# Rescheduling of the MLP helper work on the Scalar and Vector queues: seven-product weight differences, operand sums, residual word splits and square sums

A Trainium2 kernel in raw Bass, reviewed for correctness before it was run.

## The reference

~~~python
import math
import jax, jax.numpy as jnp
from jax import lax
import numpy as np
D_MODEL = 2048
BATCH = 1
SEQ = 256
DEPTH = 2
CHUNK = 64
N_A = max(1, DEPTH // 2)
N_B = DEPTH - N_A
EPS = 1e-6
PLE_DIM = 256
D_FF = 4 * D_MODEL
SSM_EXPAND = 2
D_INNER = SSM_EXPAND * D_MODEL
SSM_HEADDIM = 64
SSM_HEADS = D_INNER // SSM_HEADDIM
SSM_GROUPS = 8
SSM_STATE = 128
CONV_W = 4
GN = SSM_GROUPS * SSM_STATE
CONV_DIM = D_INNER + 2 * GN
IN_PROJ_DIM = D_INNER + CONV_DIM + SSM_HEADS
MLA_HEADS = 16
QK_NOPE = 128
QK_ROPE = 64
QK_HEAD = QK_NOPE + QK_ROPE
V_HEAD = 128
Q_LORA = 512
KV_LORA = 512
ROPE_THETA = 10000.0
Q_BLOCK = 128
kernel_name = 'yoco_mamba2_mla_hybrid'
def rmsnorm(x, g):
    xf = x.astype(jnp.float32)
    y = xf * lax.rsqrt(jnp.mean(xf * xf, axis=-1, keepdims=True) + EPS)
    return (y * g.astype(jnp.float32)).astype(x.dtype)
def rope(x, positions):
    half = x.shape[-1] // 2
    freqs = ROPE_THETA ** (-jnp.arange(half, dtype=jnp.float32) / half)
    ang = positions.astype(jnp.float32)[..., None] * freqs
    ang = ang.reshape(ang.shape[:2] + (1,) * (x.ndim - 3) + (half,))
    cos, sin = jnp.cos(ang), jnp.sin(ang)
    xf = x.astype(jnp.float32)
    x1, x2 = xf[..., :half], xf[..., half:]
    return jnp.concatenate([x1 * cos - x2 * sin, x2 * cos + x1 * sin], axis=-1).astype(x.dtype)
def causal_depthwise_conv(u, w, b):
    out = lax.conv_general_dilated(
        u, w[:, None, :].astype(u.dtype), window_strides=(1,), padding=[(CONV_W - 1, 0)],
        dimension_numbers=('NWC', 'WIO', 'NWC'), feature_group_count=u.shape[-1])
    return out + b.astype(u.dtype)
def ssd_chunked_scan(x, a, bm, cm):
    bsz, s, h, p = x.shape
    g, n = bm.shape[-2:]
    hg = h // g
    nc = s // CHUNK
    x = x.reshape(bsz, nc, CHUNK, g, hg, p)
    a = a.reshape(bsz, nc, CHUNK, g, hg).transpose(0, 1, 3, 4, 2)
    bm = bm.reshape(bsz, nc, CHUNK, g, n)
    cm = cm.reshape(bsz, nc, CHUNK, g, n)
    a_cs = jnp.cumsum(a, axis=-1)
    causal = jnp.tril(jnp.ones((CHUNK, CHUNK), dtype=bool))
    seg = a_cs[..., :, None] - a_cs[..., None, :]
    decay = jnp.exp(jnp.where(causal, seg, -jnp.inf))
    cb = jnp.einsum('bclgn,bcsgn->bcgls', cm, bm)
    y_diag = jnp.einsum('bcgls,bcghls,bcsghp->bclghp', cb, decay, x)
    decay_states = jnp.exp(a_cs[..., -1:] - a_cs)
    states = jnp.einsum('bclgn,bcghl,bclghp->bcghpn', bm, decay_states, x)
    chunk_decay = jnp.exp(a_cs[..., -1])
    def step(carry, inp):
        st, dec = inp
        return carry * dec[..., None, None] + st, carry
    init = jnp.zeros((bsz, g, hg, p, n), dtype=x.dtype)
    _, prev_states = lax.scan(step, init, (jnp.moveaxis(states, 1, 0), jnp.moveaxis(chunk_decay, 1, 0)))
    prev_states = jnp.moveaxis(prev_states, 0, 1)
    y_off = jnp.einsum('bclgn,bcghpn,bcghl->bclghp', cm, prev_states, jnp.exp(a_cs))
    return (y_diag + y_off).reshape(bsz, s, h, p)
def mamba2_mixer(hn, w_in, conv_w, conv_b, dt_bias, a_log, d_skip, norm_g, w_out):
    bsz, s, _ = hn.shape
    zxbcdt = hn @ w_in
    z = zxbcdt[..., :D_INNER]
    xbc = zxbcdt[..., D_INNER:D_INNER + CONV_DIM]
    dt = zxbcdt[..., D_INNER + CONV_DIM:]
    xbc = jax.nn.silu(causal_depthwise_conv(xbc, conv_w, conv_b))
    xs = xbc[..., :D_INNER].reshape(bsz, s, SSM_HEADS, SSM_HEADDIM).astype(jnp.float32)
    bm = xbc[..., D_INNER:D_INNER + GN].reshape(bsz, s, SSM_GROUPS, SSM_STATE).astype(jnp.float32)
    cm = xbc[..., D_INNER + GN:].reshape(bsz, s, SSM_GROUPS, SSM_STATE).astype(jnp.float32)
    dt = jax.nn.softplus(dt.astype(jnp.float32) + dt_bias.astype(jnp.float32))
    a = -jnp.exp(a_log.astype(jnp.float32))
    y = ssd_chunked_scan(xs * dt[..., None], dt * a, bm, cm)
    y = y + d_skip.astype(jnp.float32)[:, None] * xs
    y = y.reshape(bsz, s, D_INNER) * jax.nn.silu(z.astype(jnp.float32))
    y = rmsnorm(y.reshape(bsz, s, SSM_GROUPS, D_INNER // SSM_GROUPS),
                norm_g.reshape(SSM_GROUPS, D_INNER // SSM_GROUPS)).reshape(bsz, s, D_INNER)
    return y.astype(hn.dtype) @ w_out
def mla_shared_kv(h, kv_in_norm, w_dkv, ckv_norm, w_kr, w_uk, w_uv, k_nope_norm, k_rope_norm, positions):
    bsz, s, _ = h.shape
    hn = rmsnorm(h, kv_in_norm)
    c_kv = rmsnorm(hn @ w_dkv, ckv_norm)
    k_rope = rope(rmsnorm(hn @ w_kr, k_rope_norm), positions)
    k_nope = rmsnorm((c_kv @ w_uk).reshape(bsz, s, MLA_HEADS, QK_NOPE), k_nope_norm)
    v = (c_kv @ w_uv).reshape(bsz, s, MLA_HEADS, V_HEAD)
    return k_nope, k_rope, v
def chunk_causal_attention(q_nope, q_rope, k_nope, k_rope, v):
    bsz, s, h, _ = q_nope.shape
    nb = s // Q_BLOCK
    scale = QK_HEAD ** -0.5
    qn = jnp.moveaxis(q_nope.reshape(bsz, nb, Q_BLOCK, h, QK_NOPE), 1, 0)
    qr = jnp.moveaxis(q_rope.reshape(bsz, nb, Q_BLOCK, h, QK_ROPE), 1, 0)
    key_chunk = jnp.arange(s) // CHUNK
    def one_block(args):
        i, qn_b, qr_b = args
        sc = (jnp.einsum('bqhd,bkhd->bhqk', qn_b, k_nope)
              + jnp.einsum('bqhr,bkr->bhqk', qr_b, k_rope)).astype(jnp.float32) * scale
        q_chunk = (i * Q_BLOCK + jnp.arange(Q_BLOCK)) // CHUNK
        mask = key_chunk[None, :] <= q_chunk[:, None]
        probs = jax.nn.softmax(jnp.where(mask, sc, -jnp.inf), axis=-1)
        return jnp.einsum('bhqk,bkhd->bqhd', probs.astype(v.dtype), v)
    out = lax.map(one_block, (jnp.arange(nb), qn, qr))
    return jnp.moveaxis(out, 0, 1).reshape(bsz, s, h * V_HEAD)
def mla_mixer(hn, w_dq, cq_norm, w_uq, q_nope_norm, q_rope_norm, w_o, k_nope, k_rope, v, positions):
    bsz, s, _ = hn.shape
    c_q = rmsnorm(hn @ w_dq, cq_norm)
    q = (c_q @ w_uq).reshape(bsz, s, MLA_HEADS, QK_HEAD)
    q_nope = rmsnorm(q[..., :QK_NOPE], q_nope_norm)
    q_rope = rope(rmsnorm(q[..., QK_NOPE:], q_rope_norm), positions)
    return chunk_causal_attention(q_nope, q_rope, k_nope, k_rope, v) @ w_o
def sq_relu_mlp(hn, w1, w2):
    return jnp.square(jax.nn.relu(hn @ w1)) @ w2
def per_layer_input(h, p_i, g, w_gate, w_proj):
    gate = jax.nn.sigmoid(rmsnorm(h, g) @ w_gate)
    return h + gate * (p_i @ w_proj)
def setup_inputs(seed: int = 0) -> dict:
    key = jax.random.key(seed)
    keys = list(jax.random.split(key, 48))
    f32 = jnp.float32
    def nk():
        return keys.pop()
    def nrm(shape, fan_in, scale=1.0):
        return jax.random.normal(nk(), shape, f32) * (scale * fan_in ** -0.5)
    def gain(shape):
        return 1.0 + 0.05 * jax.random.normal(nk(), shape, f32)
    out_s = (2.0 * DEPTH) ** -0.5
    x = jax.random.normal(nk(), (BATCH, SEQ, D_MODEL), f32)
    p = jax.random.normal(nk(), (DEPTH, BATCH, SEQ, PLE_DIM), f32)
    positions = jnp.tile(jnp.arange(SEQ, dtype=jnp.int32)[None, :], (BATCH, 1))
    dt = jnp.exp(jax.random.uniform(nk(), (N_A, SSM_HEADS), f32, math.log(1e-3), math.log(1e-1)))
    return {
        'x': x,
        'p': p,
        'positions': positions,
        'ln_mix': gain((DEPTH, D_MODEL)),
        'ln_mlp': gain((DEPTH, D_MODEL)),
        'mlp_w1': nrm((DEPTH, D_MODEL, D_FF), D_MODEL),
        'mlp_w2': nrm((DEPTH, D_FF, D_MODEL), D_FF, out_s),
        'ple_norm': gain((DEPTH, D_MODEL)),
        'ple_gate_w': nrm((DEPTH, D_MODEL, D_MODEL), D_MODEL),
        'ple_proj_w': nrm((DEPTH, PLE_DIM, D_MODEL), PLE_DIM, out_s),
        'ssm_in_w': nrm((N_A, D_MODEL, IN_PROJ_DIM), D_MODEL),
        'ssm_conv_w': nrm((N_A, CONV_W, CONV_DIM), CONV_W),
        'ssm_conv_b': 0.02 * jax.random.normal(nk(), (N_A, CONV_DIM), f32),
        'ssm_dt_bias': dt + jnp.log(-jnp.expm1(-dt)),
        'ssm_a_log': jnp.log(jax.random.uniform(nk(), (N_A, SSM_HEADS), f32, 1.0, 16.0)),
        'ssm_d': gain((N_A, SSM_HEADS)),
        'ssm_norm': gain((N_A, D_INNER)),
        'ssm_out_w': nrm((N_A, D_INNER, D_MODEL), D_INNER, out_s),
        'kv_in_norm': gain((D_MODEL,)),
        'w_dkv': nrm((D_MODEL, KV_LORA), D_MODEL),
        'ckv_norm': gain((KV_LORA,)),
        'w_kr': nrm((D_MODEL, QK_ROPE), D_MODEL),
        'w_uk': nrm((KV_LORA, MLA_HEADS * QK_NOPE), KV_LORA),
        'w_uv': nrm((KV_LORA, MLA_HEADS * V_HEAD), KV_LORA),
        'k_nope_norm': gain((QK_NOPE,)),
        'k_rope_norm': gain((QK_ROPE,)),
        'w_dq': nrm((N_B, D_MODEL, Q_LORA), D_MODEL),
        'cq_norm': gain((N_B, Q_LORA)),
        'w_uq': nrm((N_B, Q_LORA, MLA_HEADS * QK_HEAD), Q_LORA),
        'q_nope_norm': gain((N_B, QK_NOPE)),
        'q_rope_norm': gain((N_B, QK_ROPE)),
        'mla_out_w': nrm((N_B, MLA_HEADS * V_HEAD, D_MODEL), MLA_HEADS * V_HEAD, out_s),
    }
def reference(x, p, positions, ln_mix, ln_mlp, mlp_w1, mlp_w2, ple_norm, ple_gate_w, ple_proj_w,
              ssm_in_w, ssm_conv_w, ssm_conv_b, ssm_dt_bias, ssm_a_log, ssm_d, ssm_norm, ssm_out_w,
              kv_in_norm, w_dkv, ckv_norm, w_kr, w_uk, w_uv, k_nope_norm, k_rope_norm,
              w_dq, cq_norm, w_uq, q_nope_norm, q_rope_norm, mla_out_w):
    h = x
    shared = None
    for i in range(DEPTH):
        hn = rmsnorm(h, ln_mix[i])
        if i < N_A:
            j = i
            h = h + mamba2_mixer(hn, ssm_in_w[j], ssm_conv_w[j], ssm_conv_b[j], ssm_dt_bias[j],
                                 ssm_a_log[j], ssm_d[j], ssm_norm[j], ssm_out_w[j])
        else:
            j = i - N_A
            if shared is None:
                shared = mla_shared_kv(h, kv_in_norm, w_dkv, ckv_norm, w_kr, w_uk, w_uv,
                                       k_nope_norm, k_rope_norm, positions)
            k_nope, k_rope, v = shared
            h = h + mla_mixer(hn, w_dq[j], cq_norm[j], w_uq[j], q_nope_norm[j], q_rope_norm[j],
                              mla_out_w[j], k_nope, k_rope, v, positions)
        h = h + sq_relu_mlp(rmsnorm(h, ln_mlp[i]), mlp_w1[i], mlp_w2[i])
        h = per_layer_input(h, p[i], ple_norm[i], ple_gate_w[i], ple_proj_w[i])
    return h
_drawn_inputs = setup_inputs
def setup_inputs(seed=0):
    import zlib
    import numpy as np
    out = dict(_drawn_inputs(seed))
    spreads = {}
    factors = {'ple_norm': 8.0,
     'ssm_conv_b': 4.566,
     'ssm_d': 3.398,
     'kv_in_norm': 8.0,
     'ckv_norm': 8.0,
     'k_nope_norm': 8.0,
     'k_rope_norm': 8.0,
     'cq_norm': 8.0,
     'q_nope_norm': 8.0,
     'q_rope_norm': 8.0}
    for name, (base, spread) in spreads.items():
        noise = np.random.default_rng([zlib.crc32(name.encode()), seed]).standard_normal(out[name].shape)
        drawn = base * np.exp(spread * noise) if base else spread * noise
        out[name] = __import__('jax').numpy.asarray(drawn.astype(out[name].dtype))
    for name, factor in factors.items():
        out[name] = (out[name] * factor).astype(out[name].dtype)
    return out
~~~

## The kernel before

This version passed the check below.

Parts that the change does not touch are left out, as marked.

~~~python
import math
from contextlib import ExitStack
from itertools import chain
import numpy as np
import concourse.bass as bass
from concourse import mybir
F32, F32R, BF16, I32, U16 = mybir.dt.float32, mybir.dt.float32r, mybir.dt.bfloat16, mybir.dt.int32, mybir.dt.uint16
ALU, ACT, AX = mybir.AluOpType, mybir.ActivationFunctionType, mybir.AxisListType
P = 128
TOK, NT = 256, 2
D = 2048
KT = D // P
D_FF = 4 * D
PLE = 256
EPS = 1e-6
D_INNER, HEADS, HDIM, GROUPS, STATE, CONV_W = 2 * D, 64, 64, 8, 128, 4
GW = D_INNER // GROUPS
GH = HEADS // GROUPS
GN = GROUPS * STATE
CONV_TILES = (D_INNER + 2 * GN) // P
COL_Z, COL_X, COL_B = 0, D_INNER, 2 * D_INNER
COL_DT = 2 * D_INNER + 2 * GN
MH, NOPE, ROPE, VH, LORA = 16, 128, 64, 128, 512
QH = NOPE + ROPE
HALF = ROPE // 2
QUADS, QUAD = 4, 4
THETA = 10000.0
SCALE = float(QH) ** -0.5
NB = D // 512
RAW, SPL = 8, 4
MASKED = -1e30
RUN_IN = 10, 3, 6
FIRST_NEED = {0: 1, 1: 2, 2: 3, 4: 4, 6: 5}
TINY = 1e-30
CHUNK = 64
SCRATCH = 9216
Q2 = QUAD * QH - 512
STAT = 80
SHORT = {3, 4, 11, 12, 19, 20, 31, 32}
PI_IN = 3.1415925
HADDS = 2 * (4 * NB + NB) + (GROUPS + 3) * NB + 1
LAST_PIECES = (0, 0, 512), (1, 0, 512)
DOWN_FIRST = [(n, k) for ks in (range(6), range(6, 8)) for n in range(2) for k in ks]
UP_FIRST = [(j, k) for blk in range(4) for j in range(2) for k in (2 * blk, 2 * blk + 1)]
UP_TURNS = (10, 12), (6, 8, 12)
SEVENS = 2, 5
SEVEN_TICKS = [sum(4 if m in SEVENS else 2 for m in range(n)) for n in range(KT // 2 + 1)]
BLOCKS = (4, 3, 3, 3, 3, 2)
X_PAIR, Z_PAIR = "BABABB", "ABABAA"
# ... lines 50 to 53 left out
OUT_ROUNDS = [out_blocks(r) for r in range(GROUPS - 2)]
OUT_TAIL = [[(first + m, pairs[m % 2]) for m in range(n)] for first, n, pairs in ((18, 6, "AB"), (24, 4, "BA"), (28, 4, "BA"))]
V_MIX, V_MLP, V_PLE, V_KVIN, V_CKV, V_CQ, V_KN, V_QN = 0, 32, 64, 96, 112, 116, 120, 121
V_CONV = 128
V_SSM = 384
V_ROWS = (V_QN + 1, P, (CONV_W + 1) * CONV_TILES - P, D_INNER // P)
DT, DA, NCS, WGT, SKIP = 0, 2, 4, 6, 8
CS = DA
class Walk:
# ... lines 63 to 67 left out
    def tick(self, name):
        k = self.k.get(name, 0)
        self.k[name] = k + 1
        return k
    def now(self, name, less=0):
        return self.at(name, self.k.get(name, 0) - less)
    def lands(self, g):
# ... lines 75 to 80 left out
def trunk_kernel(nc, x, p, positions, ln_mix, ln_mlp, mlp_w1, mlp_w2, ple_norm, ple_gate_w, ple_proj_w,
# ... lines 82 to 85 left out
    with ctx:
        def sb(name, shape, dt=F32):
            return ctx.enter_context(nc.sbuf_tensor(name, shape, dt))
        def sem(name):
            return ctx.enter_context(nc.semaphore(name))
        NH = NT * QUAD
# ... lines 92 to 181 left out
        acc_a, acc_b = [ctx.enter_context(nc.psum_tensor(f"acc_{n}", [P, 2, 512], F32)) for n in "ab"]
        bank = [acc_a[:, 0], acc_a[:, 1], acc_b[:, 0], acc_b[:, 1]]
        tp = ctx.enter_context(nc.psum_tensor("tp", [P, 4, TOK], F32))
        mid_both = ctx.enter_context(nc.psum_tensor("mid", [P, 2, 512], F32))
# ... lines 186 to 195 left out
        cs_dram = nc.dram_tensor("cumulative", (NT, HEADS * P), F32, kind="Internal").ap()
# ... lines 197 to 205 left out
        S = {n: sem(n) for n in (
# ... lines 207 to 311 left out
        def _(sp):
# ... lines 313 to 344 left out
            def last_lag():
                if w.tick("turned"):
                    sp.wait_ge(S["Tyt"], w.now("turned") - 1)
                else:
                    sp.wait_ge(S["cs_out"], 16 * NT)
# ... lines 350 to 492 left out
        def _(pool):
            w = Walk(pool)
            def own(ins):
                ins.then_inc(S["po"], 1)
                w.tick("po")
                pool.wait_ge(S["po"], w.now("po"))
            values = (-0.5, EPS, 1.0 / D, 1.0 / LORA, 1.0 / NOPE, 1.0 / ROPE)
            for n, v in enumerate(values):
# ... lines 501 to 546 left out
            def stream_root(n):
                pool.wait_ge(S["sums"], (n + 1) * NB)
                s = ssq[:, n]
                own(pool.tensor_tensor(s[:, :, 0:2], s[:, :, 0:2], s[:, :, 2:4], ALU.add))
# ... lines 551 to 602 left out
        def _(act):
# ... lines 604 to 639 left out
            def pair_unit(jobs=None):
# ... lines 641 to 644 left out
                for m in range(KT // 2):
# ... lines 646 to 657 left out
                    else:
                        for k in range(2):
                            split()
                            after(tick + k)
            def sums_hi(n):
                def job(before=None):
                    act.wait_ge(S["ss"], w.tick("ss") + 1)
                    act.activation(xs_both[:, n, 0], r_sb[:, 1], ACT.Copy).then_inc(S["xh"], 1)
                return job
# ... lines 667 to 673 left out
            def take(dst, pair, signal, func=ACT.Copy, n=None, late=0, root=None):
# ... lines 675 to 681 left out
                return job
            def act_hi(dst, src=None, event=None):
                def job(before=None):
                    name = event or "tm"
# ... lines 686 to 690 left out
            def squares(src, dst, signal):
# ... lines 692 to 697 left out
                last.then_inc(S[signal], 1)
            def sums(n, blk, event="hadd"):
                def job(before=None):
                    if event == "hadd":
# ... lines 702 to 706 left out
            def join_up(before=None):
                n = w.tick("tr")
                turned = turned_of_two[n % 2]
                act.wait_ge(s_turned[n % 2], 32 * (n // 2 + 1))
                act.wait_ge(S["sq"], w.now("sq"))
                act.activation(joined.rearrange("p f n -> p (f n)").bitcast(U16).rearrange("p (n s) -> p s n", s=2),
                               turned.rearrange("p s f n -> p s (f n)"), ACT.Copy).then_inc(S["jn"], 1)
            def words_of(blk, ahead=1):
                def job(before=None):
                    n = w.tick("wd")
                    words = words_of_two[n % 2]
                    act.wait_ge(S["hadd"], w.now("hadd") + ahead)
                    if n > 1:
                        act.wait_ge(S["jn"], n - 1)
# ... lines 721 to 752 left out
            def row_words_out(before=None):
                act.wait_ge(S["rjn"], w.tick("rwd"))
                act.wait_ge(S["xr"], w.now("xr"))
                for t in range(NT):
                    last = act.activation(row_words[:, t], r_sb[:, t].bitcast(U16).rearrange("p (n s) -> p s n", s=2),
# ... lines 758 to 769 left out
            def conv_silu(dst, src=None):
                def job(before=None):
                    act.wait_ge(S["cv"], w.at("cv", w.tick("cv") + 1))
                    w.tick("si")
                    act.activation(dst, tmp[:, :, :] if src is None else src, ACT.Silu).then_inc(S["si"], 1)
                return job
            def x_silu(before=None):
# ... lines 777 to 809 left out
            def y_hi(slot):
                def job(before=None):
                    act.wait_ge(S["Tyt"], w.at("Tyt", w.tick("Tyt") + 1))
                    act.wait_ge(S["gg"], w.now("Tyt"))
                    w.tick("ahi")
                    for j in range(4):
# ... lines 816 to 825 left out
            def first_hi(blk):
                return act_hi(tiles(xa, blk), first_tmp[blk])
            def half_hi(m):
                return act_hi(xa[0][:, 2 * m:2 * m + 2], tmp[:, 2 * m:2 * m + 2])
            unit({0: [half_hi(0)], 1: [half_hi(1), x_sums(0)], 2: [first_hi(1), x_sums(1)], 3: [first_hi(2)],
                  4: [x_sums(2), first_hi(3)], 5: [x_sums(3)]})
# ... lines 832 to 843 left out
            for r in range(GROUPS - 2):
                z_before = ("A" + Z_PAIR)[r]
                if r == 0:
                    unit({0: [y_hi(0)], 3: [gate_z(z_before)], 4: [exponents(0)], 5: [exponents(1)], 6: [x_silu]})
                elif BLOCKS[r] == 3:
                    unit({3: [gate_z(z_before)], 4: [exponents(0)], 5: [exponents(1)]}, halves=6)
                else:
# ... lines 851 to 855 left out
            w.skip("hadd", 4 * (GROUPS - 1))
            unit({7: [sums(1, 0), act_hi(tiles(xa, 0))]})
            def mlp(layer, pp, first):
                n = 1 + 3 * layer
# ... lines 860 to 881 left out
                def up_hi(j):
                    return act_hi(tiles(ya, j), q_t, "sq")
                one, two = (pp[0], "M"), (pp[1], "T")
                unit(first, halves=16)
                for q in range(4):
                    if q:
                        pair_unit({18: [first_shared(two[0])]})
                        unit({3: [unzip_sums(0)], 4: [unzip_sums(1)], 6: [join_up], 7: [up_hi(0)]})
                    else:
                        unit({1: [unzip(0, one, 2)], 3: [unzip(1, one)], 5: [join_up], 6: [up_hi(0)]})
                    unit({1 if q else 0: [join_up], 2: [up_hi(1)], 3: [unzip(2, two)], 5: [sums_hi(0)], 7: [join_up]})
                    pair_unit({1: [up_hi(2)], 3: [unzip(3, two)], 4: [sums_hi(1)], 8: [join_up], 9: [up_hi(3)],
                               18: [first_shared(two[0])]})
                    if q < 3:
                        pair_unit({18: [first_shared(one[0])]})
                w.skip("hadd", 3 * NB)
                act.dma_start(p_sb, p[layer, 0].rearrange("(t p) n -> p t n", p=P)).then_inc(S["pin"], 16)
                w.skip("jn", 4 * 4 + 2 + layer)
                w.skip("tr", 2)
                unit({3: [words_of(0), sums(n + 1, 0)], 7: [act_hi(tiles(xa, 0)), words_of(1), sums(n + 1, 1)]})
                unit({1: [act_hi(pt[0][:, :, :], tp[:, 0:2, :], "Tp")],
                      5: [act_hi(tiles(xa, 1)), words_of(2), sums(n + 1, 2)]})
            def gates(layer, pp):
                n = 2 + 3 * layer
                def product(j):
                    return take(lambda t: prj[:, t, c512(512 * j)], (pp[0], "M", pp[1], "M")[j], "pj", late=j + 1)
                def gate(j):
                    take_gate = take(lambda t: r_sb[:, t], pp[j % 2], "gs", ACT.Sigmoid, n)
                    def job(before):
                        if layer and j:
                            act.wait_ge(S["hadd"], w.at("hadd", w.tick("hadd") + 1))
                        take_gate(before)
                    return job
                def own_before(job, back):
                    return lambda before: job(before - back)
                unit({2: [act_hi(tiles(xa, 2))], 3: [product(0)]}, halves=4)
                unit({0: [own_before(product(1), 4)], 1: [own_before(product(2), 4), words_of(3), sums(n, 3)],
                      2: [own_before(product(3), 4)], 6: [act_hi(tiles(xa, 3))]}, halves=16)
                act.wait_ge(S["rs"], n + 1)
                w.skip("tr", 2)
                if layer == 0:
                    w.skip("tr", 3)
                    w.skip("jn", NB)
                    w.skip("Th", NB + 3)
                    unit({1: [own_before(gate(0), 2)], 3: [words_of(0), sums(n + 1, 0)], 4: [gate(1)],
                          6: [words_of(1), sums(n + 1, 1)]})
                    unit({0: [act_hi(tiles(ya, 0), joined, "jn")], 3: [act_hi(tiles(ya, 1), joined, "jn"), gate(2)],
                          5: [words_of(2), sums(n + 1, 2)]})
                    unit({2: [act_hi(tiles(ya, 2), joined, "jn")], 3: [gate(3)],
                          6: [sums(n + 1, 3), act_hi(tiles(ya, 3), tp[:, :, :], "Th")]}, gains=V_MIX + 16)
                else:
                    unit({1: [own_before(gate(0), 2)], 4: [gate(1)]})
                    unit({3: [gate(2)]})
                    act.wait_ge(S["hadd"], w.at("hadd", w.tick("hadd") + 1))
                    for m, (t, a, b) in enumerate(LAST_PIECES):
                        act.wait_ge(S["fin"], m + 1)
                        act.activation(r_sb[:, t, a:b], acc[pp[1]][t][:, a:b], ACT.Sigmoid, scale=rstd[:, n, t:t + 1])\
                            .then_inc(S["gs"], 1)
            mlp(0, "BA", {1: [act_hi(tiles(xa, 1))], 2: [words_of(2, 2)], 4: [words_of(3, 3), sums_hi(2)], 6: [sums(1, 1)],
                          7: [act_hi(tiles(xa, 2))], 8: [sums_hi(3)], 9: [sums(1, 2)], 10: [act_hi(tiles(xa, 3))],
                          12: [sums(1, 3)]})
            gates(0, "AB")
            def take_c(dst, pair, col):
                def job(before):
                    act.wait_ge(S["rs"], 4)
                    if pair:
                        take(dst, pair, "ev", n=3)(before)
                        act.wait_ge(S["ev"], w.now("ev"))
                    else:
                        act.wait_ge(S["Tn"], 2)
                        for t in range(NT):
                            last = act.activation(dst(t), tbank[:, t * ROPE:(t + 1) * ROPE], ACT.Copy,
                                                  scale=rstd[:, 3, t:t + 1])
                        last.then_inc(S["kt"], 1)
                        act.wait_ge(S["kt"], 1)
                    squares(dst, lambda t: small[:, col + t:col + t + 1], "csq")
                return job
            def kr_hi(before):
# ... lines 960 to 968 left out
            unit({1: [lambda before: take_c(lambda t: r_sb[:, t], "M", 0)(before - 1)],
                  3: [take_narrow(krow_t, "A", 0)], 4: [take_c(lambda t: kr_tm[:, t], None, 4)],
                  5: [act_hi(tiles(xa, 0))], 7: [kr_hi]}, gains=V_KVIN)
            start = w.k["G"] - 1
            def splits(n):
                for _ in range(n):
                    split(Q2 if w.k["G"] - start in SHORT else 512)
            def squared(dst, src, sums_read, scale=1.0):
                act.wait_ge(S["ev"], w.now("ev"))
                if sums_read:
                    act.wait_ge(S["st"], sums_read)
# ... lines 980 to 996 left out
            def copied(dst, gain):
                act.wait_ge(S["Tq"], w.at("Tq", w.tick("Tq") + 1))
                w.tick("qt")
                act.activation(dst, tp[:, :, :], ACT.Copy, scale=gain).then_inc(S["qt"], 1)
            def q_copy():
                copied(q_t, vt[:, V_QN:V_QN + 1])
# ... lines 1003 to 1134 left out
            out_hi(3, 0)
            splits(1)
            prob_copy()
            splits(1)
            exps(3)
            splits(1)
            out_hi(3, 1)
            splits(1)
            prob_copy()
            splits(1)
            out_hi(3, 2)
            splits(1)
            prob_copy()
            splits(1)
            out_hi(3, 3)
            w.skip("hadd", 2 * NB)
            unit({4: [act_hi(tiles(xa, 0)), sums(4, 0)], 5: [words_of(1, 1)]}, halves=7)
            mlp(1, "AB", {0: [words_of(2, 2)], 3: [act_hi(tiles(xa, 1))], 4: [words_of(3, 3)],
                          5: [sums_hi(2)], 6: [act_hi(tiles(xa, 2))], 7: [sums_hi(3)], 8: [sums(4, 1)],
                          9: [act_hi(tiles(xa, 3))], 10: [sums(4, 2)], 12: [sums(4, 3)]})
            gates(1, "BA")
        @block.vector
        def _(dve):
            w = Walk(dve)
            def own(ins):
                ins.then_inc(S["dv"], 1)
                w.tick("dv")
                dve.wait_ge(S["dv"], w.now("dv"))
            def on(event, n=None):
                dve.wait_ge(S[event], w.at(event, w.tick(event) + 1))
            def signal(ins, event):
                w.tick(event)
                ins.then_inc(S[event], 1)
            def rest(cols=512):
                g = w.tick("G")
                w.land(g)
                dve.wait_ge(S["hi"], w.at("G", g + 1))
                dve.tensor_tensor(w_lo[:, g % SPL, :, 0:cols], raw[:, g % RAW, :, 0:cols],
                                  w_hi[:, g % SPL, :, 0:cols].bitcast(F32), ALU.subtract).then_inc(S["lo"], 1)
            def rest_narrow():
                g = w.tick("G")
                w.land(g)
                dve.wait_ge(S["hi"], w.at("G", g + 1))
                v = narrow_split(g % SPL)
                dve.tensor_tensor(v[:, :, 1], narrow(raw[:, g % RAW]), v[:, :, 0].bitcast(F32), ALU.subtract)\
                    .then_inc(S["lo"], 1)
            def rest_gained(col):
# ... lines 1182 to 1184 left out
                for k in range(2):
                    last = dve.scalar_tensor_tensor(w_lo[:, g % SPL, k], raw[:, g % RAW, k], vt[:, col + k:col + k + 1],
                                                    w_hi[:, g % SPL, k].bitcast(F32), ALU.mult, ALU.subtract)
                last.then_inc(S["lo"], 1)
            def unit(jobs=None, halves=8, cols=512, gains=None):
# ... lines 1190 to 1197 left out
            def rest_made(cols=512):
                g = w.tick("G")
                dve.wait_ge(S["hi"], w.at("G", g + 1))
                if cols == 512:
                    dve.tensor_tensor(w_lo[:, g % SPL], raw[:, g % RAW], w_hi[:, g % SPL].bitcast(F32), ALU.subtract)\
                        .then_inc(S["lo"], 1)
                else:
                    dve.tensor_tensor(w_lo[:, g % SPL, 0], raw[:, g % RAW, 0], w_hi[:, g % SPL, 0].bitcast(F32),
                                      ALU.subtract).then_inc(S["lo"], 1)
            def pair_unit(jobs=None):
                before = w.k["G"]
                made = [before + SEVEN_TICKS[m] for m in SEVENS]
                def first_differences(g):
                    for n in (g, g + 1):
                        dve.wait_ge(s_raw[n % RAW], w.lands(n))
                    a, b, into = g % RAW, (g + 1) % RAW, raw[:, (g + 2) % RAW]
                    if a < b:
                        last = dve.tensor_tensor(into, raw[:, a:b + 1, 1], raw[:, a], ALU.subtract)
                    else:
                        dve.tensor_tensor(into[:, 0], raw[:, a, 1], raw[:, a, 0], ALU.subtract)
                        last = dve.tensor_tensor(into[:, 1], raw[:, b, 1], raw[:, a, 1], ALU.subtract)
                    signal(last, "tc")
                def second_sums(g):
                    a, b, made_first = raw[:, g % RAW], raw[:, (g + 1) % RAW], raw[:, (g + 2) % RAW]
                    dve.wait_ge(S["tc"], w.k["tc"])
                    signal(dve.tensor_tensor(a[:, 1], a[:, 0], made_first[:, 1], ALU.add), "tc")
                    dve.wait_ge(S["tc"], w.k["tc"])
                    signal(dve.tensor_tensor(raw[:, (g + 3) % RAW, 0], b[:, 0], a[:, 1], ALU.subtract), "tc")
                def after(tick):
                    for g in made:
                        if before + tick == g - 2:
                            first_differences(g)
                        elif before + tick == g - 1:
                            second_sums(g)
                    for job in (jobs or {}).get(tick, ()):
                        job(before)
                for m in range(KT // 2):
                    tick = SEVEN_TICKS[m]
                    if m in SEVENS:
                        for k in range(2):
                            w.land(w.k["G"])
                            rest_made()
                            after(tick + k)
                        rest_made()
                        after(tick + 2)
                        rest_made(P)
                        after(tick + 3)
                    else:
                        for k in range(2):
                            rest()
                            after(tick + k)
            def x_sums_of_seven(n, first):
                def job(before=None):
                    a = [[first[:, k, t * P:t * P + P] for k in range(2)] for t in range(NT)]
                    s1, s2, s3, s4 = (r_sb[:, 1, k * P:k * P + P] for k in range(4))
                    dve.tensor_tensor(s3, a[0][0], a[1][0], ALU.subtract)
                    own(dve.tensor_tensor(s1, a[1][0], a[1][1], ALU.add))
                    own(dve.tensor_tensor(s2, s1, a[0][0], ALU.subtract))
                    dve.tensor_tensor(s4, a[0][1], s2, ALU.subtract).then_inc(S["ss"], 1)
                return job
            def sums_lo(n):
                def job(before=None):
                    dve.wait_ge(S["xh"], w.tick("xh") + 1)
                    dve.tensor_tensor(xs_both[:, n, 1], r_sb[:, 1], xs_both[:, n, 0].bitcast(F32), ALU.subtract)\
                        .then_inc(S["xs"], 1)
                return job
            def tiles(dst, blk):
                return dst[0][:, 4 * blk:4 * blk + 4], dst[1][:, 4 * blk:4 * blk + 4]
            def lo(dst, src=None):
                def job(before=None):
                    on("ahi")
                    signal(dve.tensor_tensor(dst[1], tmp[:, :, :] if src is None else src,
                                             dst[0].bitcast(F32), ALU.subtract), "act")
                return job
            def join(before=None):
                n = w.tick("tr")
                turned = turned_of_two[n % 2]
                dve.wait_ge(s_turned[n % 2], 32 * (n // 2 + 1))
                dve.wait_ge(S["act"], w.now("act"))
                signal(dve.tensor_copy(joined.rearrange("p f n -> p (f n)").bitcast(U16)
                                       .rearrange("p (n s) -> p s n", s=2),
                                       turned.rearrange("p s f n -> p s (f n)")), "jn")
            def gain(col, event="Th", src=None):
                def job(before=None):
                    if event == "jn":
                        dve.wait_ge(S["jn"], w.now("jn"))
                    else:
                        on(event)
                    g = vt[:, col:col + 4]
                    dve.wait_ge(S["act"], w.now("act"))
                    signal(dve.tensor_tensor(tmp[:, :, :], tp[:, :, :] if src is None else src,
                                             g.unsqueeze(2).to_broadcast([P, 4, TOK]), ALU.mult), "tm")
                return job
# ... lines 1291 to 1328 left out
            def half_gain(m):
                on("Th")
                g = vt[:, V_MIX + 2 * m:V_MIX + 2 * m + 2]
                signal(dve.tensor_tensor(tmp[:, 2 * m:2 * m + 2], first_psum[0][m],
                                         g.unsqueeze(2).to_broadcast([P, 2, TOK]), ALU.mult), "tm")
            def half_lo(m):
# ... lines 1335 to 1527 left out
            def mlp(layer, pp, first):
                def gained(j):
                    return gain(V_PLE + 16 * layer + 4 * j, "jn", joined)
                def square(before):
                    w.tick("tr")
                    on("jn")
                    dve.wait_ge(S["act"], w.now("act"))
                    signal(dve.scalar_tensor_tensor(q_t, joined, 0.0, joined, ALU.max, ALU.mult), "sq")
                def up_lo(j):
                    return lo(tiles(ya, j), q_t)
                def down(n, pair):
                    def job(before):
                        dve.wait_ge(S["sv"], w.now("sv"))
                        add_scaled(pair, n, layer)(before)
                    return job
# ... lines 1543 to 1554 left out
                def up_all(c, pair):
                    def job(before):
                        dve.wait_ge(S["used"], before)
                        dve.wait_ge(S["sv"], w.now("sv"))
                        for t in range(NT):
                            v = shared_sums[t][c]
# ... lines 1561 to 1582 left out
                for q in range(4):
                    if q:
                        shared = up_shared(b)
                        pair_unit({3: [down(2, b[0]), down(3, b[1])], 18: [shared[0]], 19: [shared[1]]})
                        unit({3: [up_all(0, a[0]), up_all(1, a[1])], 6: [square], 7: [up_lo(0)]})
                        unit({1: [square], 3: [up_lo(1)], 4: [x_sums_of_seven(0, q_t[:, 0:2])], 6: [sums_lo(0)],
                              7: [square]})
                    else:
                        unit({5: [square], 7: [up_lo(0)]})
                        unit({0: [square], 3: [up_lo(1), x_sums_of_seven(0, q_t[:, 0:2])], 5: [sums_lo(0)], 7: [square]})
                        dve.wait_ge(S["rs"], 3 * layer + 2)
                    shared = add_shared(0, b)
                    pair_unit({1: [up_lo(2), x_sums_of_seven(1, q_t[:, 2:4])], 5: [sums_lo(1)], 8: [square],
                               10: [up_lo(3)], 18: [shared[0]], 19: [shared[1]]})
                    if q < 3:
                        shared = add_shared(2, a)
                        pair_unit({3: [down(0, a[0]), down(1, a[1])], 18: [shared[0]], 19: [shared[1]]})
                qq = pp[1], pp[0]
                unit({2: [down(0, a[0])], 3: [down(1, a[1])], 6: [join, gained(0)]})
                unit({0: [lo(tiles(xa, 0))], 1: [lo((pt[0][:, :, :], pt[1][:, :, :]), tp[:, 0:2, :])],
                      3: [down(2, qq[0])], 4: [join, gained(1)], 6: [lo(tiles(xa, 1))]})
            def gates(layer, pp):
                def gated(j):
# ... lines 1606 to 1612 left out
                    return job
                unit({1: [join, gain(V_PLE + 16 * layer + 8, "jn", joined)], 2: [lo(tiles(xa, 2))],
                      3: [add_scaled(pp[1], 3, layer)]}, halves=4)
                unit({5: [join, gain(V_PLE + 16 * layer + 12, "jn", joined)], 7: [lo(tiles(xa, 3))]}, halves=16)
                if layer == 0:
                    w.skip("Th", 1)
                    unit({1: [gated(0)], 4: [gated(1)], 7: [join]})
                    unit({1: [lo(tiles(ya, 0), joined)], 2: [join], 3: [gated(2)], 4: [lo(tiles(ya, 1), joined)]})
                    unit({1: [join], 3: [lo(tiles(ya, 2), joined), gated(3)], 7: [lo(tiles(ya, 3), tp[:, :, :])]},
                         gains=V_MIX + 16)
                else:
                    unit({1: [gated(0)], 4: [gated(1)]})
                    unit({3: [gated(2)]})
                    for t, a, b in LAST_PIECES:
                        on("gs")
                        cols = slice(D - 512 + a, D - 512 + b)
                        own(dve.tensor_tensor(r_sb[:, t, a:b], r_sb[:, t, a:b], prj[:, t, cols], ALU.mult))
                        signal(dve.tensor_tensor(h[:, t, cols], h[:, t, cols], r_sb[:, t, a:b], ALU.add), "hadd")
            add_out = lambda n: before_out(add("BA"[n % 2], n, 2 * n + 2))
            in_gain = lambda col: gain(V_MLP + col, "jn", joined)
            mlp(0, "BA", {0: [lo(tiles(xa, 0))], 1: [gain(V_MLP + 4), add_out(2)], 2: [lo(tiles(xa, 1))],
                          3: [add_out(3), x_sums_of_seven(2, tmp[:, 0:2])], 5: [sums_lo(2)], 6: [join, in_gain(8)],
                          8: [lo(tiles(xa, 2)), x_sums_of_seven(3, tmp[:, 2:4])], 9: [sums_lo(3), join, in_gain(12)],
                          11: [lo(tiles(xa, 3))]})
            gates(0, "AB")
            def normalised(v, col, n):
                dve.wait_ge(S["crs"], n)
                for t in range(NT):
                    last = dve.tensor_scalar(v[:, t], v[:, t], small[:, col + t:col + t + 1], None, ALU.mult)
                return last
            def normal_cq(before):
                normalised(r_sb, 6, 1).then_inc(S["cn"], 1)
            def gained_kr(before):
                g = w.k["G"]
                dve.wait_ge(s_raw[g % RAW], w.lands(g))
                v = narrow(raw[:, g % RAW])
                dve.tensor_tensor(v, v, vt[:, V_KVIN:V_KVIN + KT].unsqueeze(2).to_broadcast([P, KT, ROPE]),
                                  ALU.mult).then_inc(S["krw"], 1)
            dve.wait_ge(S["rope"], 1)
            gained_kr(None)
            rest_narrow()
            def rotate(dst, v, cs, sn, a, b):
                dve.tensor_tensor(a, v[0], cs, ALU.mult)
                own(dve.tensor_tensor(b, v[1], sn, ALU.mult))
                own(dve.tensor_tensor(dst[0], a, b, ALU.subtract))
                dve.tensor_tensor(a, v[1], cs, ALU.mult)
                own(dve.tensor_tensor(b, v[0], sn, ALU.mult))
# ... lines 1660 to 1672 left out
            def q_rotated():
# ... lines 1674 to 1678 left out
                own(dve.tensor_tensor(a, a, sa, ALU.mult))
                dve.tensor_tensor(qrp4[:, :, :, 0:HALF], qrp4[:, :, :, 0:HALF], b, ALU.subtract)
                own(dve.tensor_tensor(qrp4[:, :, :, HALF:ROPE], qrp4[:, :, :, HALF:ROPE], a, ALU.add))
            def q_scaled():
# ... lines 1683 to 1689 left out
            def r_lo():
                on("qh")
                v = qrp[:, :, 0:ROPE]
                signal(dve.tensor_tensor(v, v, qrp[:, :, ROPE:P], ALU.subtract), "qrot")
            def k_sums():
                on("hs")
# ... lines 1696 to 1726 left out
            def key_lo(before=None):
                dve.wait_ge(S["kh"], 1)
                v = krp[:, 1, :, 0:ROPE]
                own(dve.tensor_tensor(krp[:, 1, :, ROPE:P], v, krp[:, 0, :, 0:ROPE], ALU.subtract))
                dve.tensor_tensor(v, v, krp[:, 0, :, 0:ROPE], ALU.subtract).then_inc(S["cn"], 1)
            unit({1: [normal_cq], 4: [gain(V_CQ)], 5: [lo(tiles(xa, 0))], 6: [key_rope]}, gains=V_KVIN)
            start = w.k["G"] - 1
# ... lines 1734 to 1830 left out
            out_lo(3, 0)
            rests(1)
            out_add("B", 1, 49)
            rests(1)
            maxima(3)
            probabilities(3)
            rests(1)
            out_lo(3, 1)
            rests(2)
            out_lo(3, 2)
            out_add("A", 2, 53)
            rests(2)
            out_lo(3, 3)
            unit({0: [lambda before: out_add("B", 3, 57)], 2: [lambda before: out_add("A", 0, 59)],
                  3: [gain(V_MLP + 16)], 4: [lo(tiles(xa, 0)), lambda before: out_add("B", 1, 61)],
                  6: [lambda before: out_add("A", 2, 63)]}, halves=7)
            mlp(1, "AB", {2: [lambda before: add("B", 3, 0)(before), join, in_gain(20)], 4: [lo(tiles(xa, 1)), x_sums_of_seven(2, tmp[:, 0:2])],
                          5: [sums_lo(2), join, in_gain(24)], 7: [lo(tiles(xa, 2)), x_sums_of_seven(3, tmp[:, 2:4])],
                          8: [sums_lo(3), join, in_gain(28)], 10: [lo(tiles(xa, 3))]})
            gates(1, "BA")
        @block.tensor
        def _(pe):
            w = Walk(pe)
            def hold(banks, event):
                for b in banks:
                    if b in w.busy:
                        name, k = w.busy[b]
                        pe.wait_ge(S[name], w.at(name, k))
                k = w.tick(event) + 1
                for b in banks:
                    w.busy[b] = event, k
            def on(event):
                pe.wait_ge(S[event], w.at(event + "'", w.tick(event + "'") + 1))
            def half_chunk(x, tile, pair, first, last, cols=512):
                g = w.tick("G")
                pe.wait_ge(S["lo"], w.at("G", g + 1))
                for k in range(2):
# ... lines 1868 to 1881 left out
            def three(dst, x_hi, x_lo, g, c, first, last):
# ... lines 1883 to 1885 left out
                return pe.matmul(dst, x_lo, wh, start=False, stop=last)
            def pair_unit(x, sums, banks, shared, event, ready, need=None):
                hold(banks, event)
                w.tick(event)
# ... lines 1890 to 1893 left out
                for m in range(KT // 2):
                    if need and m % 2 == 0:
                        pe.wait_ge(S["act"], need[m // 2])
                    if m in SEVENS:
                        n = SEVENS.index(m)
                        first, last = n == 0, n == len(SEVENS) - 1
                        s1, s2, s3, s4 = ([xs_both[:, sums + n, part, k * P:k * P + P] for part in range(2)] for k in range(4))
                        pe.wait_ge(S["xs"], ready + n)
                        if first:
# ... lines 1903 to 1905 left out
                        three(p1[:, :], *x_part(2 * m, 0), g, 0, first, last)
                        three(p6[:, :], *s2, g, 1, first, last).then_inc(S["used"], 1)
                        g = w.tick("G")
                        pe.wait_ge(S["lo"], g + 1)
                        three(acc[banks[0]][0][:, :], *x_part(2 * m + 1, 0), g, 0, False, False)
                        three(acc[banks[1]][0][:, :], *s4, g, 1, False, False).then_inc(S["used"], 1)
                        g = w.tick("G")
                        pe.wait_ge(S["lo"], g + 1)
# ... lines 1914 to 2091 left out
            def mlp(layer, pp):
                def up(j, banks):
                    unit(xa, banks[j % 2], "wd")
                def turn_p():
                    pe.wait_ge(S["pin"], 16 * (layer + 1))
                    hold("T", "act")
                    flip(lambda j, t: p_sb[:, t, P * j:P * j + P], feature, 2, NT).then_inc(S["Tp"], 1)
                base = 32 + 32 * layer + 12
                w.skip("act", 2 + layer)
# ... lines 2101 to 2250 left out
            def weigh(i, j):
                if j == 0:
                    pe.wait_ge(S["ev"], ev_heads + 4 * i + 4)
                pe.wait_ge(S["ptc"], w.now("ptc"))
                hold("U", "act")
                v = [vtm[i % 2][:, t, j * VH:(j + 1) * VH] for t in range(NT)]
# ... lines 2257 to 2310 left out
_INS = ["x", "p", "positions", "ln_mix", "ln_mlp", "mlp_w1", "mlp_w2", "ple_norm", "ple_gate_w", "ple_proj_w",
# ... lines 2312 to 2314 left out
def kernel(**inputs):
# ... lines 2316 to 2319 left out
    for name in _INS:
        a = np.ascontiguousarray(inputs[name])
        arrays[f"in_{name}"] = a
        args.append(nc.dram_tensor(f"in_{name}", a.shape, mybir.dt.from_np(a.dtype), kind="ExternalInput").ap())
    out = nc.dram_tensor("out_0", (1, TOK, D), F32, kind="ExternalOutput").ap()
# ... lines 2325 to 2328 left out
~~~

## The change

The change spreads side jobs more evenly between the weight splits, so that neither the Scalar nor the Vector engine holds up a chunk the Tensor engine is waiting for. The derived weight chunks of each seven-product pair are formed two ticks earlier. The low and high parts of the second operand sum are taken later. Two word splits at the end of the MLP move one tick earlier and the square sums there move later, and `x_sums_of_seven` now waits for its own last result, because the next job no longer implies that wait.

~~~diff
--- before.py
+++ after.py
@@ -897,11 +897,11 @@
                 w.skip("hadd", 3 * NB)
                 act.dma_start(p_sb, p[layer, 0].rearrange("(t p) n -> p t n", p=P)).then_inc(S["pin"], 16)
                 w.skip("jn", 4 * 4 + 2 + layer)
                 w.skip("tr", 2)
-                unit({3: [words_of(0), sums(n + 1, 0)], 7: [act_hi(tiles(xa, 0)), words_of(1), sums(n + 1, 1)]})
-                unit({1: [act_hi(pt[0][:, :, :], tp[:, 0:2, :], "Tp")],
-                      5: [act_hi(tiles(xa, 1)), words_of(2), sums(n + 1, 2)]})
+                unit({3: [words_of(0)], 4: [sums(n + 1, 0)], 6: [words_of(1)], 7: [act_hi(tiles(xa, 0))]})
+                unit({0: [sums(n + 1, 1)], 1: [act_hi(pt[0][:, :, :], tp[:, 0:2, :], "Tp")], 4: [words_of(2)],
+                      5: [act_hi(tiles(xa, 1))], 6: [sums(n + 1, 2)]})
             def gates(layer, pp):
                 n = 2 + 3 * layer
                 def product(j):
                     return take(lambda t: prj[:, t, c512(512 * j)], (pp[0], "M", pp[1], "M")[j], "pj", late=j + 1)
@@ -937,9 +937,9 @@
                         act.wait_ge(S["fin"], m + 1)
                         act.activation(r_sb[:, t, a:b], acc[pp[1]][t][:, a:b], ACT.Sigmoid, scale=rstd[:, n, t:t + 1])\
                             .then_inc(S["gs"], 1)
             mlp(0, "BA", {1: [act_hi(tiles(xa, 1))], 2: [words_of(2, 2)], 4: [words_of(3, 3), sums_hi(2)], 6: [sums(1, 1)],
-                          7: [act_hi(tiles(xa, 2))], 8: [sums_hi(3)], 9: [sums(1, 2)], 10: [act_hi(tiles(xa, 3))],
+                          7: [act_hi(tiles(xa, 2))], 9: [sums(1, 2)], 10: [act_hi(tiles(xa, 3))], 11: [sums_hi(3)],
                           12: [sums(1, 3)]})
             gates(0, "AB")
             def take_c(dst, pair, col):
                 def job(before):
@@ -1149,10 +1149,10 @@
             out_hi(3, 3)
             w.skip("hadd", 2 * NB)
             unit({4: [act_hi(tiles(xa, 0)), sums(4, 0)], 5: [words_of(1, 1)]}, halves=7)
             mlp(1, "AB", {0: [words_of(2, 2)], 3: [act_hi(tiles(xa, 1))], 4: [words_of(3, 3)],
-                          5: [sums_hi(2)], 6: [act_hi(tiles(xa, 2))], 7: [sums_hi(3)], 8: [sums(4, 1)],
-                          9: [act_hi(tiles(xa, 3))], 10: [sums(4, 2)], 12: [sums(4, 3)]})
+                          5: [sums_hi(2)], 6: [act_hi(tiles(xa, 2))], 8: [sums(4, 1)], 9: [act_hi(tiles(xa, 3))],
+                          10: [sums_hi(3), sums(4, 2)], 12: [sums(4, 3)]})
             gates(1, "BA")
         @block.vector
         def _(dve):
             w = Walk(dve)
@@ -1224,11 +1224,11 @@
                     dve.wait_ge(S["tc"], w.k["tc"])
                     signal(dve.tensor_tensor(raw[:, (g + 3) % RAW, 0], b[:, 0], a[:, 1], ALU.subtract), "tc")
                 def after(tick):
                     for g in made:
-                        if before + tick == g - 2:
+                        if before + tick == g - 4:
                             first_differences(g)
-                        elif before + tick == g - 1:
+                        elif before + tick == g - 3:
                             second_sums(g)
                     for job in (jobs or {}).get(tick, ()):
                         job(before)
                 for m in range(KT // 2):
@@ -1252,9 +1252,10 @@
                     s1, s2, s3, s4 = (r_sb[:, 1, k * P:k * P + P] for k in range(4))
                     dve.tensor_tensor(s3, a[0][0], a[1][0], ALU.subtract)
                     own(dve.tensor_tensor(s1, a[1][0], a[1][1], ALU.add))
                     own(dve.tensor_tensor(s2, s1, a[0][0], ALU.subtract))
-                    dve.tensor_tensor(s4, a[0][1], s2, ALU.subtract).then_inc(S["ss"], 1)
+                    signal(dve.tensor_tensor(s4, a[0][1], s2, ALU.subtract), "ss")
+                    dve.wait_ge(S["ss"], w.now("ss"))
                 return job
             def sums_lo(n):
                 def job(before=None):
                     dve.wait_ge(S["xh"], w.tick("xh") + 1)
@@ -1631,10 +1632,10 @@
             add_out = lambda n: before_out(add("BA"[n % 2], n, 2 * n + 2))
             in_gain = lambda col: gain(V_MLP + col, "jn", joined)
             mlp(0, "BA", {0: [lo(tiles(xa, 0))], 1: [gain(V_MLP + 4), add_out(2)], 2: [lo(tiles(xa, 1))],
                           3: [add_out(3), x_sums_of_seven(2, tmp[:, 0:2])], 5: [sums_lo(2)], 6: [join, in_gain(8)],
-                          8: [lo(tiles(xa, 2)), x_sums_of_seven(3, tmp[:, 2:4])], 9: [sums_lo(3), join, in_gain(12)],
-                          11: [lo(tiles(xa, 3))]})
+                          8: [lo(tiles(xa, 2)), x_sums_of_seven(3, tmp[:, 2:4])], 9: [join, in_gain(12)],
+                          11: [lo(tiles(xa, 3))], 12: [sums_lo(3)]})
             gates(0, "AB")
             def normalised(v, col, n):
                 dve.wait_ge(S["crs"], n)
                 for t in range(NT):
@@ -1845,9 +1846,9 @@
                   3: [gain(V_MLP + 16)], 4: [lo(tiles(xa, 0)), lambda before: out_add("B", 1, 61)],
                   6: [lambda before: out_add("A", 2, 63)]}, halves=7)
             mlp(1, "AB", {2: [lambda before: add("B", 3, 0)(before), join, in_gain(20)], 4: [lo(tiles(xa, 1)), x_sums_of_seven(2, tmp[:, 0:2])],
                           5: [sums_lo(2), join, in_gain(24)], 7: [lo(tiles(xa, 2)), x_sums_of_seven(3, tmp[:, 2:4])],
-                          8: [sums_lo(3), join, in_gain(28)], 10: [lo(tiles(xa, 3))]})
+                          8: [join, in_gain(28)], 10: [lo(tiles(xa, 3))], 11: [sums_lo(3)]})
             gates(1, "BA")
         @block.tensor
         def _(pe):
             w = Walk(pe)
~~~

## The check

The check is the build for the chip, then a run in the instruction-level simulator with its race detector on. The run must end, and the outputs must be finite and agree with the reference within bounds. The ways it can end:

A. it passes
B. a data race: two accesses to the same memory (SBUF, PSUM or DRAM) that nothing orders, a PSUM bank conflict among them
C. a semaphore race: a wait that different increments can meet, or an increment or clear that is not ordered with a wait and can change what the wait sees
D. deadlock or hang: instructions wait on each other for ever, whether the build finds the cycle, the simulator stops, or the run times out
E. NaN or inf turns up in an output or on the way
F. wrong values: finite, but they differ from the reference by more than the check allows
G. a read of memory that was never written or still holds another tile's data, or an access out of bounds
H. the build refuses the kernel: no space, an operand or instruction that the hardware rules do not allow, or a check of the builder such as low-precision accumulation
I. the chip stops the program with an error

## The review, before the run

**Derived weight chunks, `first_differences` and `second_sums`.** This is the riskiest move. `SEVEN_TICKS` is 0, 2, 4, 8, 10, 12, 16, 18, 20, so `made` is `before+4` and `before+12`. With `g - 4` and `g - 3` the jobs fall on ticks 0/1 and 8/9. All four ticks reach `after`, because m=0 and m=3 are ordinary pairs, so nothing is skipped.

Slot reuse, with `RAW = 8`:
- `first_differences(g)` writes the slot of chunk g-6, and `second_sums(g)` writes the slot of g-5.
- At tick 0 these are `before-2` and `before-1`. At tick 8/9 they are the earlier made chunks `before+6` and `before+7`.
- DVE has already run `rest` or `rest_made` on them. Each of those waited on `S["hi"]`, so ACT has finished reading too.
- The overwritten `a[:, 1]` has only `first_differences` as a reader of its old value, and the `tc` wait orders that.
- The order of the three `tc` increments is unchanged, so a count-based wait on ACT keeps its meaning.

Load availability:
- DVE at tick τ now waits for chunk τ+5. With eight slots, that load needs only chunk τ-3 to be consumed, and `lo` has already reached τ+1.
- `UP_TURNS` fits turns placed eight loads after the ACT job that makes the words. A turn queued before load τ+5 then depends on ACT tick τ-3 or earlier.
- In the first down pair, `unzip(3)` at ACT tick 3 needs the previous unit's PSUM result and earlier joins. It needs nothing that DVE does after tick 0, so no cycle closes.
- The SP code is not shown, so this is the place that deserves the least trust.

**`x_sums_of_seven`.** `signal` ticks `ss` once per increment, and the self-wait uses that same count. ACT's first `sums_hi` waits for 1, so `ss` appears to have no other producer. In `mlp(0)`, `in_gain(12)` now overwrites `tmp` at tick 9 without the `xh` wait that used to precede it. ACT's read of `tmp` for block 2 is closed by `lo(tiles(xa, 2))`, which waits on `ahi`.

**`r_sb[:, 1]` living longer.**
- `mlp(0)`: written at DVE tick 8, read by ACT at 11 and by DVE at 12.
- `mlp(1)`: written at 7, read at 10 and 11.
- The visible jobs between are `join`, `in_gain`, `lo`, `act_hi` and `sums`. The discard target of `sums` is hidden. If it is the one `squares` uses, it is not `r_sb`, because `take_c` squares `r_sb` and keeps it.
- The next writer, `x_sums_of_seven(0, ...)`, comes after `sums_lo(3)`, which waited on `xh`.
- The order of `ss`, `xh` and `xs` events is still 2, 3, 0, 1, so the PE's `ready + n` holds. Entries 2 and 3 are first needed in the q=1 up pair.

**Cycles between ACT and DVE in the first units.** In `mlp(0)`, `act_hi(xa, 3)` at 10 needs DVE 9, `sums_hi(3)` at 11 needs DVE 8, and `sums_lo(3)` at 12 needs ACT 11. In `mlp(1)` the pairs are 9 on 8, 10 on 7 and 11 on 10. Every wait points backwards.

**End of the MLP: `words_of` against `sums`.** `words_of` waits for `w.now("hadd") + ahead`, so its order against `sums` matters. Starting from N:
- `words_of(0)` waits for N+1, then `sums 0` ticks.
- `words_of(1)` waits for N+2, then `sums 1` ticks at tick 0 of the next unit.
- `words_of(2)` waits for N+3, then `sums 2` ticks at tick 6.
- `words_of(3)` in `gates` waits for N+4.

All targets are as before. DVE provides them at ticks 2 and 3 of the first unit and tick 3 of the second, ahead of each ACT wait. The `jn` guard for `words_of(2)` is the join at DVE tick 6 of the first unit. Words are produced earlier, never later, so the turn queue cannot starve.

**Square sums.** Each of those at the end of the MLP is later than before, but the last of each group (`sums(n,3)`, `sums(1,3)`, `sums(4,3)`) stays put. `stream_root` therefore fires at the same point. `h` is not rewritten until gates that need `rs`.

**Numerics and shapes.** Operands and arithmetic are identical, and there is no new tile, access pattern or PSUM access.

Chances: A 0.88, B 0.04, C 0.01, D 0.04, E 0.005, F 0.015, G 0.005, H 0.003, I 0.002.

Forecast: A

## The result

The version failed with a data race.

~~~text
RaceCondition: Single-core race (core 0)
WRITE(raw) without proper synchronization with prior op READ(raw) which is DVE instruction #695, but this WRITE is only synchronized with DVE instructions through #693.
Prior Instruction I-7993 : DVE TensorTensor wait:S[hi]>=256 out=[dt.float32r@w_set+7168:[[8192, 128], [1, 1024]]] in=[dt.float32@raw_set+7168:[[8192, 128], [1, 1024]], dt.float32@w_set+6144:[[8192, 128], [1, 1024]]] op=AluOpType.subtract  update:S[lo]++1
Current Instruction I-8004 : DVE TensorTensor wait:S[loaded6]>=528 out=[dt.float32@raw_set+7168:[[8192, 128], [1, 1024]]] in=[dt.float32@raw_set+5632:[[8192, 128], [1024, 2], [1, 512]], dt.float32@raw_set+5120:[[8192, 128], [1, 1024]]] op=AluOpType.subtract  update:S[tc]++1
~~~

## The repair

A later version passed the same check. Against the failing version:

~~~diff
--- before.py
+++ after.py
@@ -1204,18 +1204,19 @@
                 else:
                     dve.tensor_tensor(w_lo[:, g % SPL, 0], raw[:, g % RAW, 0], w_hi[:, g % SPL, 0].bitcast(F32),
                                       ALU.subtract).then_inc(S["lo"], 1)
             def pair_unit(jobs=None):
                 before = w.k["G"]
                 made = [before + SEVEN_TICKS[m] for m in SEVENS]
                 def first_differences(g):
                     for n in (g, g + 1):
                         dve.wait_ge(s_raw[n % RAW], w.lands(n))
+                    dve.wait_ge(S["lo"], w.at("G", g - RAW + 4))
                     a, b, into = g % RAW, (g + 1) % RAW, raw[:, (g + 2) % RAW]
                     if a < b:
                         last = dve.tensor_tensor(into, raw[:, a:b + 1, 1], raw[:, a], ALU.subtract)
                     else:
                         dve.tensor_tensor(into[:, 0], raw[:, a, 1], raw[:, a, 0], ALU.subtract)
                         last = dve.tensor_tensor(into[:, 1], raw[:, b, 1], raw[:, a, 1], ALU.subtract)
                     signal(last, "tc")
                 def second_sums(g):
                     a, b, made_first = raw[:, g % RAW], raw[:, (g + 1) % RAW], raw[:, (g + 2) % RAW]
~~~

## Why

**The fault.** `if before + tick == g - 4:` and `elif before + tick == g - 3:` move the derived-chunk jobs two ticks earlier. The old ticks also supplied, without saying so, the ordering that let these jobs overwrite `raw`.

`first_differences(g)` writes `raw[:, (g + 2) % RAW]`. With `RAW = 8` that slot last held chunk g-6, which an earlier `rest` or `rest_made` on DVE read. Program order on DVE does not count as completion; a wait must show that the subtract has finished, and `S["lo"]` is its completion count.

**The message in numbers.** The prior instruction waits `S[hi]>=256`, so it is the `rest` of chunk 255. It reads `raw_set+7168`, which is slot 7 (255 mod 8). The writer reads slots 5 and 6 and writes slot 7. With `loaded6>=528`, or 33 increments of 16, chunk g+1 is 262 and g is 261. Then g+2 = 263 falls on slot 7, and g-6 = 255.

Counting weight chunks from the shapes gives 160 + 1 for the input projection, 64 for the output projection, then 16 + 8 + 8. That makes `before` 257 in the first `pair_unit` of `mlp(0)`, so g = before+4 and the job runs at tick 0. Part of this count rests on lines left out.

**What was ordered at that moment.**
- Tick 0 first runs the `rest` of chunk 257, which waits `hi >= 258`. `w_hi` has `SPL = 4` slots, so the split of chunk 257 must follow the `rest` of chunk 253. The split's own wait is not printed; this is inferred from the reuse and from the earlier version passing.
- The load of chunk 262 reuses slot 6, so it must follow the `rest` of chunk 254. This too is inferred.
- Nothing covers chunk 255. This fits "#695 … only synchronized … through #693" if #693 is chunk 254, `sums_lo(0)` lies between, and #695 is chunk 255.

At the old tick g-2, the `hi` wait of `rest(g-2)` reached back four chunks, to exactly g-6. At g-1 it reached g-5, the slot `second_sums` writes. Two ticks earlier it reaches only g-8 and g-7. The load of g+1 adds g-7. Neither reaches g-5, but `second_sums` first waits on `S["tc"]` for `first_differences`, which was issued after the `rest` of g-5; the tool's "through #693" counts a queue up to an instruction, so that wait probably covers g-5. The `first_differences` of the second derived pair, at tick 8, lost its cover by the same arithmetic. The tool stopped at the first case.

**The repair.** One line: `dve.wait_ge(S["lo"], w.at("G", g - RAW + 4))`. For g = 261 it asks `lo >= 257`, so chunks up to 256 are finished. That covers g-6 for `first_differences` and g-5 for the later `second_sums`, which sits behind this wait in the same queue. Each `lo` increment hangs on the subtract that reads `raw`, so the wait is a real completion order and does not merely silence the check. It waits on DVE's own earlier subtracts, so it adds no cycle, and the later version passed.

**Not involved.** The later version left the `sums`, `words_of`, `sums_hi` and `sums_lo` moves and the new `S["ss"]` wait unchanged. They have no part in this race. Restoring `g - 2` and `g - 1` alone should also remove it; not run.

## On a chip

Harm on a chip is not shown. The reader and the overwriting write are both Vector instructions, with at least the subtracts of chunks 256 and 257 between them. The Trainium skill's page "VectorE: DVE Perf Modes" measures stale data for a read straight after an unsynchronised write and says one intervening Vector instruction removes it; it gives no measurement for a write after a read, so whether a chip could go wrong here is not settled.

## The review in hindsight

The review put this move first and found the right slots: chunks g-6 and g-5, `before-2` and `before-1` at tick 0. The step that failed was "DVE has already run `rest` or `rest_made` on them. Each of those waited on `S["hi"]`, so ACT has finished reading too." The second sentence holds for ACT's reads. The first took issue order on DVE for completion; a wait on `hi` before an instruction says nothing of when that instruction itself finishes.

The code shows the rule. `own` waits on `S["dv"]` after DVE's own instruction, and `second_sums` waits on `S["tc"]` for its own engine. The review applied that rule to `x_sums_of_seven`, because `in_gain(12)` overwrites `tmp` that the same engine had read. The same question put to `raw` would have asked which semaphore proves `rest(g-6)` complete.

The distance then gives the answer. `SPL = 4` lets a `hi` wait vouch for a subtract four chunks back, which is g-6 from g-2 but only g-8 from g-4. B was left at 0.04.

## What to carry to other kernels

When a job is moved earlier on the Vector queue, name the semaphore wait or the explicit drain that proves each earlier access to its destination complete. For two Vector instructions, an earlier place in the queue does not satisfy the race detector. Recompute how far back every inherited wait reaches: an ordering carried by a ring of four slots holds at distance four and is gone at distance two. Apply the test to reads that the writing engine itself made, as well as to those of other engines.
